# A change to a kernel

A Trainium2 kernel in Tile. Each change is traced through the code before it is run; then its result is given, and at the end why.

## The inputs

From the reference program:

~~~python
D_MODEL = 2048
BATCH = 1
SEQ = 512
DEPTH = 1
D_MIX = D_MODEL
GLA_HEADS = 4
GLA_DK = 64
GLA_DV = 128
GLA_GATE_RANK = 16
GLA_GATE_NORMALIZER = 16.0
HGRN_HEADS = 4
HGRN_DK = 128
HGRN_DV = 128
MLA_HEADS = 8
MLA_Q_RANK = 512
MLA_KV_RANK = 512
MLA_NOPE = 128
MLA_ROPE = 64
MLA_DV = 128
ROPE_THETA = 10000.0
D_FF = -(-8 * D_MODEL // (3 * 256)) * 256
CHUNK = 64
Q_BLOCK = 128
EPS = 1e-6
IN_SIZES = (
    GLA_HEADS * GLA_DK,
    GLA_HEADS * GLA_DK,
    GLA_HEADS * GLA_DV,
    GLA_GATE_RANK,
    GLA_HEADS * GLA_DV,
    HGRN_HEADS * HGRN_DK,
    HGRN_HEADS * HGRN_DK,
    HGRN_HEADS * HGRN_DV,
    HGRN_HEADS * HGRN_DV,
    MLA_Q_RANK,
    MLA_KV_RANK,
    MLA_ROPE,
)
D_IN = sum(IN_SIZES)
kernel_name = "hybrid_gla_hgrn2_mla_sandwich_trunk"
_first_inputs = setup_inputs
_narrow_inputs = setup_inputs
~~~

The reference program's inputs, by name, type and shape:

~~~text
x: float32 [1, 512, 2048]
positions: int32 [1, 512]
attn_pre_norm: float32 [1, 2048]
w_in: float32 [1, 2048, 4688]
gla_gate_w2: float32 [1, 16, 256]
gla_gate_b: float32 [1, 256]
gla_out_norm: float32 [1, 128]
hgrn_lb_logits: float32 [1, 512]
hgrn_out_norm: float32 [1, 128]
mla_q_norm: float32 [1, 512]
mla_wq_b: float32 [1, 512, 1536]
mla_kv_norm: float32 [1, 512]
mla_wkv_b: float32 [1, 512, 2048]
mla_out_norm: float32 [1, 1024]
w_out: float32 [1, 2048, 2048]
attn_post_norm: float32 [1, 2048]
ffn_pre_norm: float32 [1, 2048]
w_gate: float32 [1, 2048, 5632]
w_up: float32 [1, 2048, 5632]
w_down: float32 [1, 5632, 2048]
ffn_post_norm: float32 [1, 2048]
~~~

## The kernel

This version passes the check below. Parts that the changes do not touch are left out, as marked.

~~~python
from contextlib import ExitStack
import numpy as np
import concourse.bass as bass
import concourse.tile as tile
from concourse import mybir
F32 = mybir.dt.float32
F32R = mybir.dt.float32r
I32 = mybir.dt.int32
U8 = mybir.dt.uint8
AF = mybir.ActivationFunctionType
ALU = mybir.AluOpType
PSUM = bass.MemoryType.PSUM
P = 128
S = 512
D = 2048
KT = D // P
DFF = 5632
FT = DFF // P
EPS = 1e-6
NTT = S // P
NU = 62
NMIX = 17
NEXT = 24
NLAST = 4
NWS, NWH, NWL = 3, 2, 2
LEVELS = (64, 32, 16, 8, 4, 2, 1)
O_GQ, O_GK, O_GV, O_GLOW, O_GOUT = 0, 256, 512, 1024, 1040
O_HQ, O_HF, O_HI, O_HOUT = 1552, 2064, 2576, 3088
O_QC, O_KVC, O_KPE = 3600, 4112, 4624
C_PRE, C_POST, C_FFN = 0, 16, 32
C_MQ, C_MKV, C_MO = 48, 52, 56
C_GO, C_HO, C_LB, C_GB = 64, 65, 66, 70
C_INVF, C_SGN = 72, 73
NCC = 74
TWO_PI = 2.0 * np.pi
M23 = float(1.5 * 2 ** 23)
M34 = float(1.5 * 2 ** 34)
def _bits12(v):
    m, e = np.frexp(v)
    return float(np.ldexp(np.floor(m * 4096.0), e - 12))
CW1 = _bits12(TWO_PI)
CW2 = _bits12(TWO_PI - CW1)
CW3 = float(np.float32(TWO_PI - CW1 - CW2))
class Net:
    def __init__(self, tc, t, out):
        self.tc = tc
        self.nc = tc.nc
        self.t = t
        self.out = out
        self.uid = 0
    def nm(self, s):
        self.uid += 1
        return f"{s}{self.uid}"
    def u(self, dt=F32):
        return self.U.tile([P, 512], dt, tag="u", name=self.nm("u"))
    def mx(self, dt=F32):
        return self.M.tile([P, 512], dt, tag="m", name=self.nm("m"))
    def sm(self, n=4, dt=F32):
        return self.C.tile([P, 8], dt, tag="small", name=self.nm("sm"), bufs=24)[:, :n]
    def acc(self):
        return self.PA.tile([P, 512], F32, tag="acc", name=self.nm("acc"))
    def aux(self):
        return self.PX.tile([P, 512], F32, tag="aux", name=self.nm("aux"))
    def hp(self, off=40000):
        return self.tc.high_priority(off)
    def wsplit(self, src, n=1024):
        nc = self.nc
        with self.hp():
            st = self.R.tile([P, 1024], F32, tag="ws", name=self.nm("ws"), bufs=NWS)[:, :n]
            nc.sync.dma_start(st, src)
            h = self.R.tile([P, 1024], F32R, tag="wh", name=self.nm("wh"), bufs=NWH)[:, :n]
            nc.scalar.activation(h, st, AF.Copy)
            lo = self.R.tile([P, 1024], F32R, tag="wl", name=self.nm("wl"), bufs=NWL)[:, :n]
            nc.vector.tensor_tensor(lo, st, h, op=ALU.subtract)
        return h, lo
    def mm3(self, ps, ah, al, bh, bl, start, stop):
        mm = self.nc.tensor.matmul
        mm(ps, lhsT=ah, rhs=bh, start=start, stop=False)
        mm(ps, lhsT=ah, rhs=bl, start=False, stop=False)
        mm(ps, lhsT=al, rhs=bh, start=False, stop=stop)
    def split(self, src, hi=None, lo=None, alloc=None):
        alloc = alloc or self.u
        hi = alloc(F32R) if hi is None else hi
        lo = alloc(F32R) if lo is None else lo
        self.nc.scalar.activation(hi, src, AF.Copy)
        self.nc.vector.tensor_tensor(lo, src, hi, op=ALU.subtract)
        return hi, lo
    def gemm_fm(self, w, blk, xs, evac, ps=None):
        nk = len(xs)
        ps = ps or [self.acc(), self.acc()]
        for kc in range(nk // 4):
            wh, wl = self.wsplit(w[blk, kc])
# ... lines 93 to 98 left out
        with self.hp():
            for c in range(2):
                evac(c, ps[c])
    def gemm_tm(self, w, blk, xs, evac):
        nk = len(xs)
        ps = [self.acc() for _ in range(NTT)]
        for kc in range(nk // 2):
            wh, wl = self.wsplit(w[blk, kc])
            for k2 in range(2):
                k = kc * 2 + k2
                xh, xl = xs[k]
                ws = slice(k2 * 512, (k2 + 1) * 512)
                for tt in range(NTT):
                    ts = slice(tt * P, (tt + 1) * P)
                    self.mm3(ps[tt], xh[:, ts], xl[:, ts], wh[:, ws], wl[:, ws],
                             k == 0, k == nk - 1)
        with self.hp():
            for tt in range(NTT):
                evac(tt, ps[tt])
    def rstd(self, ss, n, cols):
        nc = self.nc
        v = self.sm(cols)
        nc.vector.tensor_scalar(v, ss, 1.0 / n, EPS, op0=ALU.mult, op1=ALU.add)
        ii = self.sm(cols, I32)
        nc.vector.tensor_scalar(ii, v.bitcast(I32), 1, None, op0=ALU.logical_shift_right)
        y = self.sm(cols)
        nc.vector.tensor_scalar(y.bitcast(I32), ii, -1.0, 1597463007.0,
                                op0=ALU.mult, op1=ALU.add)
        w = self.sm(cols)
        for _ in range(3):
            nc.vector.tensor_tensor(w, y, y, op=ALU.mult)
            nc.vector.scalar_tensor_tensor(w, w, -0.5, v, op0=ALU.mult, op1=ALU.mult)
            nc.vector.scalar_tensor_tensor(y, w, 1.5, y, op0=ALU.add, op1=ALU.mult)
        return y
    def colsum(self, sqs, ps=None):
        ps = self.aux()[:, :NTT] if ps is None else ps
        for tt in range(NTT):
            for i, sq in enumerate(sqs):
                self.nc.tensor.matmul(ps[:, tt:tt + 1], lhsT=sq[:, tt * P:(tt + 1) * P],
                                      rhs=self.one, start=i == 0, stop=i == len(sqs) - 1)
        return ps
    def bcast(self, r):
        ps = self.aux()
        for tt in range(NTT):
            self.nc.tensor.matmul(ps[:, tt * P:(tt + 1) * P],
                                  lhsT=r[:, tt:tt + 1].broadcast_to([P, P]),
                                  rhs=self.ident, start=True, stop=True)
        return ps
    def colrms(self, sqs, n):
        return self.rstd(self.colsum(sqs), n, NTT)
    def run(self, ctx):
        tc, nc, t = self.tc, self.nc, self.t
        E = ctx.enter_context
        self.C = E(tc.tile_pool(name="cst", bufs=1))
        self.R = E(tc.tile_pool(name="ring", bufs=1))
        self.U = E(tc.tile_pool(name="uni", bufs=NU))
        self.PA = E(tc.tile_pool(name="pacc", bufs=4, space=PSUM))
        self.PX = E(tc.tile_pool(name="paux", bufs=4, space=PSUM))
        self.consts()
        with tc.tile_pool(name="mix", bufs=NMIX) as self.M:
            c = lambda shape, dt, name: self.M.tile(shape, dt, name=name, bufs=1)
            self.rmask = c([P, 512], F32, "rmask")
# ... lines 161 to 166 left out
        with tc.tile_pool(name="ext", bufs=NEXT, reuse_waits="tile") as self.M:
            self.ffn()
    def consts(self):
        nc, t = self.nc, self.t
        c = lambda shape, dt, name: self.C.tile(shape, dt, name=name)
        self.col = c([P, NCC], F32, "col")
        nc.scalar.dma_start(self.col, t["cols"])
        self.ident = c([P, P], F32, "ident")
        nc.scalar.dma_start(self.ident, t["ident"])
        self.one = c([P, 1], F32, "one")
        nc.gpsimd.memset(self.one, 1.0)
        self.lmask = c([P, 7 * 64], U8, "lmask")
    def g(self, i):
        return self.col[:, i:i + 1]
    def load_xk(self, k):
        nc, t = self.nc, self.t
        with self.hp():
            st = self.mx()
            nc.sync.dma_start(st, t["xT"][k])
            xh, xl = self.u(F32R), self.u(F32R)
            nc.scalar.activation(xh, st, AF.Copy, scale=self.g(C_PRE + k))
            nc.vector.scalar_tensor_tensor(xl, st, self.g(C_PRE + k), xh,
                                           op0=ALU.mult, op1=ALU.subtract)
            self.x.append((xh, xl))
        if k == 0:
            self.xss = st
            nc.scalar.activation(st, st, AF.Square)
        else:
            nc.scalar.activation(st, st, AF.Square)
            (nc.vector if k % 2 else nc.gpsimd).tensor_tensor(self.xss, self.xss, st, op=ALU.add)
    def first_blocks(self, w, evac):
        nc, t = self.nc, self.t
        self.x = []
        ps = [[self.acc(), self.acc()] for _ in range(2)]
        for kc in range(KT // 4):
            for b in range(2):
                if kc == 0 and b == 0:
                    self.load_xk(0)
                wh, wl = self.wsplit(w[b, kc])
                if kc == 0 and b == 0:
                    for k in range(1, 4):
                        self.load_xk(k)
                if b == 1 and kc < 3:
                    for k in range(kc * 4 + 4, kc * 4 + 8):
                        self.load_xk(k)
                for k4 in range(4):
                    k = kc * 4 + k4
                    xh, xl = self.x[k]
                    for c in range(2):
                        sl = slice(k4 * 256 + c * P, k4 * 256 + (c + 1) * P)
                        self.mm3(ps[b][c], wh[:, sl], wl[:, sl], xh, xl, k == 0, k == KT - 1)
        self.rx = self.C.tile([P, NTT], F32, name="rx")
        with self.hp():
            nc.vector.tensor_copy(self.rx, self.colrms([self.xss], D))
            nc.scalar.copy(self.rbx, self.bcast(self.rx))
        for b in range(2):
            for c in range(2):
                evac(c, ps[b][c])
        lm = self.mx(I32)[:, :7 * 64]
        nc.scalar.dma_start(lm, t["lmask"])
        nc.vector.tensor_copy(self.lmask, lm)
        nc.scalar.dma_start(self.rmask, t["rmask"])
        nc.scalar.dma_start(self.causal, t["causal"])
        nc.scalar.dma_start(self.w2[64:80, :], t["w2"])
    def mixer(self):
        nc, t = self.nc, self.t
        wf, wt = t["wf"], t["wt"]
        def scaled(dst, fn=None, mul=None):
            def ev(c, ps):
                o = self.u()
                dst.append(o)
                if mul is None:
                    nc.vector.tensor_tensor(o, ps, self.rbx, op=ALU.mult)
                else:
                    nc.vector.scalar_tensor_tensor(o, ps, mul, self.rbx,
                                                   op0=ALU.mult, op1=ALU.mult)
                if fn is not None:
                    nc.scalar.activation(o, o, fn)
            return ev
        def tokmaj(dst):
            def ev(tt, ps):
                o = self.u()
                dst.append(o)
                nc.scalar.activation(o, ps, AF.Copy, scale=self.rx[:, tt:tt + 1])
            return ev
        hf, hq, hi, gk, gq, gv, gate, qc, kvc = ([] for _ in range(9))
# ... lines 253 to 260 left out
        def hgrn(h):
            k, b = self.hgrn_prep(h, hf[h])
            yield
            yield from self.gla_group(hq[h], k, b, 1.0, [(hi, h, 0, P, 4 + h)], done)
        def gla(p):
            b = self.gla_prep(p, kpe)
            yield
            yield from self.gla_group(gq[p], gk[p], b, 1.0 / 16.0,
                                      [(gv, 2 * p, 0, 64, 2 * p),
                                       (gv, 2 * p + 1, 64, 128, 2 * p + 1)], done)
        def weave(*gens):
            gens = list(gens)
            while gens:
                for g in list(gens):
                    if next(g, 0) == 0:
                        gens.remove(g)
# ... lines 277 to 297 left out
        def finish():
            for idx, o, r in done:
                gain = self.g(C_GO if idx < 4 else C_HO)
                sg = gates[idx]
                nc.vector.tensor_tensor(sg, self.bcast(r), sg, op=ALU.mult)
                nc.vector.scalar_tensor_tensor(sg, o, gain, sg, op0=ALU.mult, op1=ALU.mult)
                y[idx] = sg
# ... lines 305 to 307 left out
    def prep_lb(self):
        nc = self.nc
        lg = self.col[:, C_LB:C_LB + 4]
        c = lambda n: self.C.tile([P, 4], F32, name=n)
# ... lines 312 to 321 left out
        nc.scalar.activation(self.lbc, lb, AF.Ln, scale=-1.0, bias=1.0)
        nc.vector.tensor_scalar(self.lbn, self.lba, -1.0, None, op0=ALU.mult)
    def softlog(self, src, bias=0.0):
        nc = self.nc
        l = self.mx()
        nc.scalar.activation(l, src, AF.Abs, bias=bias)
        nc.scalar.activation(l, l, AF.Exp, scale=-1.0)
        nc.scalar.activation(l, l, AF.Ln, bias=1.0)
        return l
    def scan(self, lg):
        b = self.mx()
        self.nc.vector.tensor_tensor_scan(b, self.rmask, lg, 0.0, op0=ALU.mult, op1=ALU.add)
        return b
    def hgrn_prep(self, h, x):
        nc = self.nc
        l = self.softlog(x)
        nc.vector.scalar_tensor_tensor(x, x, 0.0, l, op0=ALU.min, op1=ALU.subtract)
        nc.vector.tensor_scalar(x, x, self.lbc[:, h:h + 1], None, op0=ALU.add)
        l2 = self.softlog(x, self.lbn[:, h:h + 1])
        nc.vector.scalar_tensor_tensor(l, x, self.lba[:, h:h + 1], l2, op0=ALU.max, op1=ALU.add)
        b = self.scan(l)
        nc.scalar.activation(x, l, AF.Exp)
        nc.vector.tensor_scalar(x, x, -1.0, 1.0, op0=ALU.mult, op1=ALU.add)
        return x, b
    def low80(self):
        nc, t = self.nc, self.t
        ps = self.acc()
        for kc in range(2):
            wh, wl = self.wsplit(t["w80"][kc], 640)
            for k8 in range(8):
                k = kc * 8 + k8
                sl = slice(k8 * 80, (k8 + 1) * 80)
                self.mm3(ps[:80, :], wh[:, sl], wl[:, sl], *self.x[k], k == 0, k == KT - 1)
        o = self.u()
        with self.hp():
            nc.vector.tensor_tensor(o[:80], ps[:80], self.rbx[:80], op=ALU.mult)
        return o
    def gla_prep(self, p, low):
        nc = self.nc
        ps = self.aux()
        nc.tensor.matmul(ps, lhsT=self.w2[64:80, p * P:(p + 1) * P], rhs=low[64:80, :],
                         start=True, stop=True)
        z = self.mx()
        nc.scalar.activation(z, ps, AF.Identity, bias=self.g(C_GB + p))
        l = self.softlog(z)
        nc.vector.scalar_tensor_tensor(z, z, 0.0, l, op0=ALU.min, op1=ALU.subtract)
        return self.scan(z)
    def gla_group(self, q, k, b, esc, heads, done):
# ... lines 370 to 372 left out
        A = []
        for (_, _, p0, p1, _) in heads:
# ... lines 375 to 385 left out
        for li, s in enumerate(LEVELS):
# ... lines 387 to 401 left out
            qt = self.M.tile([P, 256], F32, tag="qt", name=self.nm("qt"), bufs=4)
# ... lines 403 to 420 left out
        nc.scalar.activation(e, b, AF.Exp, scale=esc)
# ... lines 422 to 432 left out
        ps = self.aux()
# ... lines 434 to 437 left out
        ps = self.aux()
# ... lines 439 to 442 left out
        st = self.mx()
# ... lines 444 to 451 left out
        for hi, (v, vh, p0, p1, idx) in enumerate(heads):
# ... lines 453 to 466 left out
        rs = self.rstd(pss, P, NTT * nh)
        for hi, (idx, o) in enumerate(res):
            done.append((idx, o, rs[:, hi * NTT:(hi + 1) * NTT]))
    def rope_tables(self):
# ... lines 471 to 473 left out
        V = nc.vector
# ... lines 475 to 487 left out
        nc.scalar.activation(self.sinT, r, AF.Sin, scale=self.g(C_SGN))
        nc.scalar.activation(r, r, AF.Sin, scale=0.5)
        nc.scalar.activation(r, r, AF.Square)
        V.tensor_scalar(self.cosT, r, -2.0, 1.0, op0=ALU.mult, op1=ALU.add)
    def rope(self, x, p1, y):
        nc = self.nc
        xs = self.mx()
        for b in range(0, p1, 64):
            nc.scalar.copy(xs[b:b + 32], x[b + 32:b + 64])
            nc.scalar.copy(xs[b + 32:b + 64], x[b:b + 32])
        nc.gpsimd.tensor_tensor(xs[:p1], xs[:p1], self.sinT[:p1], op=ALU.mult)
        nc.vector.tensor_tensor(y[:p1], x[:p1], self.cosT[:p1], op=ALU.mult)
        nc.vector.tensor_tensor(y[:p1], y[:p1], xs[:p1], op=ALU.add)
    def rope_k(self, low):
        nc = self.nc
        y = self.mx()
        self.rope(low, 64, y)
        nc.scalar.copy(y[64:128], y[0:64])
        self.split(y, self.kph, self.kpl)
    def lat_norm(self, xs, c0):
        nc = self.nc
        sqs = []
        for x in xs:
            sq = self.mx()
            nc.scalar.activation(sq, x, AF.Square)
            sqs.append(sq)
        ps = self.bcast(self.colrms(sqs, 512))
        for i, x in enumerate(xs):
            nc.vector.scalar_tensor_tensor(x, x, self.g(c0 + i), ps, op0=ALU.mult, op1=ALU.mult)
    def mla(self, qn, kvn, y):
        nc, t = self.nc, self.t
        mm = nc.tensor.matmul
        scale = (128 + 64) ** -0.5
        ssum = self.u()
# ... lines 522 to 526 left out
                def ev_v(tt, ps):
                    o = self.u()
                    nc.scalar.copy(o, ps)
                    v.append(o)
# ... lines 531 to 579 left out
        def transp(s, nk):
            pt = self.aux()
            for c in range(0, nk, P):
                nc.tensor.transpose(pt[:, c:c + P], s[:, c:c + P], self.ident)
            pT = self.mx()
            nc.scalar.copy(pT[:, :nk], pt[:, :nk])
            return pT
        po = None
        def pv(h, tt, pT):
            nonlocal po
            ts = slice(tt * P, (tt + 1) * P)
            if tt == 0:
                po = self.aux()
            v = vs[h // 4]
            for kt in range(tt + 1):
                mm(po[:, ts], lhsT=v[kt][:, (h % 4) * P:(h % 4 + 1) * P],
                   rhs=pT[:, kt * P:(kt + 1) * P], start=kt == 0, stop=kt == tt)
            if tt < NTT - 1:
                return
            gain = self.g(C_MO + h)
            hi, lo = self.u(F32R), self.u(F32R)
            nc.scalar.activation(hi, po, AF.Copy, scale=gain)
            nc.vector.scalar_tensor_tensor(lo, po, gain, hi, op0=ALU.mult, op1=ALU.subtract)
            y[8 + h] = (hi, lo)
            if h == 0:
                nc.scalar.activation(ssum, po, AF.Square)
            else:
                sq = self.mx()
                nc.scalar.activation(sq, po, AF.Square)
                nc.gpsimd.tensor_tensor(ssum, ssum, sq, op=ALU.add)
# ... lines 610 to 612 left out
        su, pu = {}, {}
        NUN = 8 * NTT
        for i in range(NUN + 3):
            if i < NUN:
                su[i] = scores(i // NTT, i % NTT)
            if i % NTT == 1 and i // NTT + 2 < 8:
                prep(i // NTT + 2)
            if i == 26:
                self.wout_pre(y)
            j = i - 2
            if 0 <= j < NUN:
                pu[j] = transp(su.pop(j), (j % NTT + 1) * P)
            j = i - 3
            if j >= 0:
                pv(j // NTT, j % NTT, pu.pop(j))
        self.rbm = self.u()
        nc.scalar.copy(self.rbm, self.bcast(self.colrms([ssum], 1024)))
    def wout_chunk(self, y, b, kc, ps, ts=slice(0, S)):
        wh, wl = self.wsplit(self.t["wo"][b, kc])
        for k4 in range(4):
            k = kc * 4 + k4
            yh, yl = y[k]
            for c in range(2):
                sl = slice(k4 * 256 + c * P, k4 * 256 + (c + 1) * P)
                self.mm3(ps[c][:, ts], wh[:, sl], wl[:, sl], yh[:, ts], yl[:, ts],
                         k % 8 == 0, k % 8 == 7)
    def wout_pre(self, y):
        for i in range(8):
            y[i] = self.split(y[i])
        self.wps = {}
        for b in range(2):
            self.wps[b] = [self.acc(), self.acc()]
            for kc in range(2):
                self.wout_chunk(y, b, kc, self.wps[b])
    def wout(self, y):
        nc, t = self.nc, self.t
        self.ms, self.xr = [], []
        mss = self.mx()
        def evac(b, p1, p2, ts=slice(0, S), first=True):
            for c in range(2):
                k = 2 * b + c
                if first:
                    self.ms.append(self.u())
                m = self.ms[k][:, ts]
                nc.vector.tensor_tensor(m, p2[c][:, ts], self.rbm[:, ts], op=ALU.mult)
                nc.vector.tensor_tensor(m, m, p1[c][:, ts], op=ALU.add)
                if k == 0:
                    nc.scalar.activation(mss, m, AF.Square)
                else:
                    sq = self.mx()[:, ts]
                    nc.scalar.activation(sq, m, AF.Square)
                    (nc.vector if k > 11 else nc.gpsimd).tensor_tensor(
                        mss[:, ts], mss[:, ts], sq, op=ALU.add)
        def loadx(k):
            x = self.u() if k < 10 else self.mx()
            nc.sync.dma_start(x, t["xT"][k])
            self.xr.append(x)
        p2 = {b: [self.aux(), self.aux()] for b in range(2)}
        for kc in range(2, 4):
            for b in range(2):
                self.wout_chunk(y, b, kc, p2[b])
        with self.hp():
            for b in range(2):
                evac(b, self.wps[b], p2[b])
        for b in range(2, 7):
            p1, p2 = [self.acc(), self.acc()], [self.aux(), self.aux()]
            for kc in range(4):
                self.wout_chunk(y, b, kc, (p1, p2)[kc // 2])
            for k in range(3 * (b - 2), min(16, 3 * (b - 2) + 4 if b == 6 else 3 * (b - 1))):
                loadx(k)
            with self.hp():
                evac(b, p1, p2)
        p1, p2 = [self.acc(), self.acc()], [self.aux(), self.aux()]
        halves = (slice(0, 256), slice(256, 512))
        self.us = []
        rm = self.mx()
        ss = self.mx()
        for hf, ts in enumerate(halves):
            for kc in range(4):
                self.wout_chunk(y, 7, kc, (p1, p2)[kc // 2], ts)
            with self.hp():
                evac(7, p1, p2, ts, hf == 0)
                ps = self.aux()
                for i, tt in enumerate((2 * hf, 2 * hf + 1)):
                    nc.tensor.matmul(ps[:, i:i + 1], lhsT=mss[:, tt * P:(tt + 1) * P],
                                     rhs=self.one, start=True, stop=True)
                r = self.rstd(ps[:, :2], D, 2)
                pb = self.aux()
                for i in range(2):
                    nc.tensor.matmul(pb[:, i * P:(i + 1) * P],
                                     lhsT=r[:, i:i + 1].broadcast_to([P, P]),
                                     rhs=self.ident, start=True, stop=True)
                nc.scalar.copy(rm[:, ts], pb[:, :256])
            for k in range(KT):
                m, x = self.ms[k][:, ts], self.xr[k][:, ts]
                nc.vector.scalar_tensor_tensor(m, m, self.g(C_POST + k), rm[:, ts],
                                               op0=ALU.mult, op1=ALU.mult)
                (nc.gpsimd if k % 2 else nc.vector).tensor_tensor(x, x, m, op=ALU.add)
                if hf == 0:
                    self.us.append((self.u(F32R), self.u(F32R)))
                uh, ul = self.us[k][0][:, ts], self.us[k][1][:, ts]
                gf = self.g(C_FFN + k)
                nc.scalar.activation(uh, x, AF.Copy, scale=gf)
                nc.vector.scalar_tensor_tensor(ul, x, gf, uh, op0=ALU.mult, op1=ALU.subtract)
                if k == 0:
                    nc.scalar.activation(ss[:, ts], x, AF.Square)
                else:
                    sq = self.mx()[:, ts]
                    nc.scalar.activation(sq, x, AF.Square)
                    nc.gpsimd.tensor_tensor(ss[:, ts], ss[:, ts], sq, op=ALU.add)
        self.hs = []
        self.r2 = self.C.tile([P, 512], F32, name="r2")
        self.ffn_block(0, halves)
        nc.scalar.copy(self.r2, self.bcast(self.colrms([ss], D)))
        self.ffn_evac(0)
        self.x2d = t["x2d"]
        for kq in range(4):
            for tt in range(NTT):
                ps = self.aux()
                for k4 in range(4):
                    nc.tensor.transpose(ps[:, k4 * P:(k4 + 1) * P],
                                        self.xr[kq * 4 + k4][:, tt * P:(tt + 1) * P], self.ident)
                o = self.mx()
                nc.scalar.copy(o, ps)
                nc.scalar.dma_start(self.x2d[tt, kq], o)
    def ffn_block(self, b, tss=(slice(0, S),)):
        al = self.aux if b % 2 else self.acc
        self.pgu = pg, pu = [al(), al()], [al(), al()]
        for ts in tss:
            for kc in range(4):
                for w, ps in ((self.t["wg"], pg), (self.t["wu"], pu)):
                    wh, wl = self.wsplit(w[b, kc])
                    for k4 in range(4):
                        k = kc * 4 + k4
                        uh, ul = self.us[k]
                        for c in range(2):
                            sl = slice(k4 * 256 + c * P, k4 * 256 + (c + 1) * P)
                            self.mm3(ps[c][:, ts], wh[:, sl], wl[:, sl], uh[:, ts], ul[:, ts],
                                     k == 0, k == KT - 1)
    def ffn_evac(self, b):
        nc = self.nc
        pg, pu = self.pgu
        with self.hp():
            for c in range(2):
                h = self.u() if len(self.hs) < NU - 34 else self.mx()
                g = self.mx()
                nc.vector.tensor_tensor(g, pg[c], self.r2, op=ALU.mult)
                nc.scalar.activation(g, g, AF.Silu)
                nc.vector.tensor_tensor(h, pu[c], self.r2, op=ALU.mult)
                nc.vector.tensor_tensor(h, h, g, op=ALU.mult)
                self.hs.append(h)
    def ffn(self):
        nc, t = self.nc, self.t
        for b in range(1, DFF // 256):
            self.ffn_block(b)
            self.ffn_evac(b)
        hs = self.hs
        del self.us
        gr = [self.u() for _ in range(4)]
        for i in range(4):
            nc.scalar.dma_start(gr[i], t["grow"][:, i * 512:(i + 1) * 512].broadcast_to([P, 512]))
        x2 = {}
        for tt in range(NTT):
            for c in range(4):
                x2[tt, c] = self.u()
                nc.scalar.dma_start(x2[tt, c], self.x2d[tt, c])
        fg, ssc = {}, {}
        def evac(p, tt, ps):
            if p == 0:
                ssc[tt] = self.C.tile([P, 4], F32, name=f"ssc{tt}")
            for c in range(2):
                cc = p * 2 + c
                f = self.u()
                nc.scalar.activation(f, ps[c], AF.Square, accum_out=ssc[tt][:, cc:cc + 1])
                nc.vector.tensor_tensor(f, ps[c], gr[cc], op=ALU.mult)
                fg[tt, cc] = f
        for p in range(2):
            ps = {tt: (self.acc(), self.aux()) for tt in range(NTT)}
            nlast = NLAST if p else 0
            for k in range(FT - nlast):
                wh, wl = self.wsplit(t["wd"][p, k])
                with self.hp():
                    hh, hl = self.split(hs[k])
                for tt in range(NTT):
                    ts = slice(tt * P, (tt + 1) * P)
                    for c in range(2):
                        cs = slice(c * 512, (c + 1) * 512)
                        self.mm3(ps[tt][c], hh[:, ts], hl[:, ts], wh[:, cs], wl[:, cs],
                                 k == 0, k == FT - 1)
            if not p:
                for tt in range(NTT):
                    evac(p, tt, ps[tt])
                continue
            last = []
            for k in range(FT - nlast, FT):
                with self.hp():
                    st = self.R.tile([P, 1024], F32, tag="ws", name=self.nm("ws"), bufs=NWS)
                    nc.sync.dma_start(st, t["wd"][p, k])
                    last.append((self.split(hs[k]), [self.split(st[:, :512]),
                                                     self.split(st[:, 512:])]))
            for tt in range(NTT):
                ts = slice(tt * P, (tt + 1) * P)
                for i, ((hh, hl), w) in enumerate(last):
                    for c in range(2):
                        self.mm3(ps[tt][c], hh[:, ts], hl[:, ts], *w[c], False, i == nlast - 1)
                evac(p, tt, ps[tt])
                ss = self.sm(1)
                nc.vector.reduce_sum(ss, ssc[tt], axis=mybir.AxisListType.X)
                r = self.rstd(ss, D, 1)
                for cc in range(4):
                    nc.vector.scalar_tensor_tensor(fg[tt, cc], fg[tt, cc], r, x2[tt, cc],
                                                   op0=ALU.mult, op1=ALU.add)
                    nc.sync.dma_start(self.out[tt * P:(tt + 1) * P, cc * 512:(cc + 1) * 512],
                                      fg[tt, cc])
def _fm(w, cols=None):
    if cols is not None:
        w = w[:, cols]
    k, n = w.shape
    return np.ascontiguousarray(
        w.reshape(k // 512, 4, P, n // 256, 256).transpose(3, 0, 2, 1, 4)
    ).reshape(n // 256, k // 512, P, 1024)
def _tm(w, cols):
    w = w[:, cols]
    k, n = w.shape
    return np.ascontiguousarray(
        w.reshape(k // 256, 2, P, n // 512, 512).transpose(3, 0, 2, 1, 4)
    ).reshape(n // 512, k // 256, P, 1024)
def _r(a, n):
    return np.arange(a, a + n)
def _layout(i):
    f = {k: np.asarray(v) for k, v in i.items()}
    a = {}
    a["xT"] = np.ascontiguousarray(
        f["x"][0].T).reshape(KT, P, S)
    w = f["w_in"][0]
    a["wf"] = _fm(w, np.concatenate([
        _r(O_HF, 512), _r(O_HQ, 512), _r(O_GK, 256), _r(O_GQ, 256), _r(O_GOUT, 512),
        _r(O_HOUT, 512), _r(O_QC, 512), _r(O_KVC, 512)]))
    a["wt"] = _tm(w, np.concatenate([_r(O_HI, 512), _r(O_GV, 512)]))
    a["w80"] = np.ascontiguousarray(
        w[:, np.concatenate([_r(O_KPE, 64), _r(O_GLOW, 16)])]
        .reshape(2, 8, P, 80).transpose(0, 2, 1, 3)).reshape(2, P, 640)
    q = f["mla_wq_b"][0]
    kv = f["mla_wkv_b"][0]
    a["wqr"] = np.ascontiguousarray(
        q[:, np.concatenate([_r(192 * h + 128, 64) for h in range(8)])]
        .reshape(4, P, 4, P).transpose(2, 1, 0, 3)).reshape(4, P, 512)
    a["wqk"] = _fm(np.concatenate(
        [m[:, c] for h in range(8) for m, c in ((q, _r(192 * h, 128)), (kv, _r(256 * h, 128)))],
        axis=1))
    a["wkvv"] = _tm(kv, np.concatenate([_r(256 * h + 128, 128) for h in range(8)]))
    a["wo"] = _fm(f["w_out"][0])
    a["wg"] = _fm(f["w_gate"][0])
    a["wu"] = _fm(f["w_up"][0])
    a["wd"] = np.ascontiguousarray(
        f["w_down"][0].reshape(FT, P, 2, 1024).transpose(2, 0, 1, 3))
    a["w2"] = np.ascontiguousarray(f["gla_gate_w2"][0])
    a["pos"] = np.ascontiguousarray(f["positions"].reshape(1, S))
    a["grow"] = np.ascontiguousarray(f["ffn_post_norm"].reshape(1, D))
    T = lambda n: f[n][0].reshape(-1, P).T
    invf = np.float32(10000.0) ** (-np.arange(0, 64, 2, dtype=np.float32) / np.float32(64.0))
    sgn = np.where(np.arange(P) % 64 < 32, -1.0, 1.0).astype(np.float32)
    a["cols"] = np.ascontiguousarray(np.concatenate([
        T("attn_pre_norm"), T("attn_post_norm"), T("ffn_pre_norm"), T("mla_q_norm"),
        T("mla_kv_norm"), T("mla_out_norm"), T("gla_out_norm"), T("hgrn_out_norm"),
        T("hgrn_lb_logits"), T("gla_gate_b"), np.tile(invf, 4)[:, None], sgn[:, None]], axis=1))
# ... lines 879 to 887 left out
def kernel(**inputs):
# ... lines 889 to 892 left out
    t = {n: nc.dram_tensor(n + "_in", v.shape, mybir.dt.from_np(v.dtype),
                           kind="ExternalInput").ap() for n, v in arrays.items()}
    t["x2d"] = nc.dram_tensor("x2d", (4, 4, P, 512), F32, kind="Internal").ap()
    out = nc.dram_tensor("out_y", (S, D), F32, kind="ExternalOutput").ap()
# ... lines 897 to 901 left out
~~~

## The check

Each version is built for the chip and then run in the instruction-level simulator with its race detector on. The run must end, and the outputs must be finite and agree with the reference within bounds. A version can fail by a data race, a semaphore race, a deadlock, NaN or inf, wrong values, a read of memory that it has not written, or a refusal by the build. The simulator fills memory that was never written with NaN and refuses most reads of bytes that still belong to an earlier tile. Tile gives a tile its slot at its first write; tiles of one tag take their slots in the order in which the code first writes them, while other ready work may be reordered; a deadlock over slots is found when the kernel is built. The race detector takes semaphore waits and drains, with what follows from them, as order. Queue order serves between TensorE's matmuls and transposes, except in the row-tile case below; on another engine it does not order a compute instruction's write after an earlier compute instruction's read, whatever the distance. It also counts as data races, when nothing orders them, two engines on one PSUM bank and 32-partition quadrant, reads included; two matmuls from different row tiles of one tiling mode into one bank and quadrant; and two Pool instructions in which different Q7 cores both read or both write the same 16 partitions, the cores being counted from each operand's start partition. A wait on an engine's compute instruction covers its earlier compute instructions. Most reads of SBUF or PSUM bytes last written under another tensor's name are refused, padding included.

## Change 1, to the kernel above

~~~diff
--- before.py
+++ after.py
@@ -18,11 +18,14 @@
 FT = DFF // P
 EPS = 1e-6
 NTT = S // P
-NU = 62
+NU = 60
 NMIX = 17
 NEXT = 24
-NLAST = 4
-NWS, NWH, NWL = 3, 2, 2
+NLAST = 6
+NBA = 5
+XLOAD = {2: range(5), 3: range(5, 10), 4: range(10, 16)}
+NWARM = 10
+NWS, NWH, NWL = 3, 5, 5
 LEVELS = (64, 32, 16, 8, 4, 2, 1)
 O_GQ, O_GK, O_GV, O_GLOW, O_GOUT = 0, 256, 512, 1024, 1040
 O_HQ, O_HF, O_HI, O_HOUT = 1552, 2064, 2576, 3088
@@ -41,6 +44,13 @@
 CW1 = _bits12(TWO_PI)
 CW2 = _bits12(TWO_PI - CW1)
 CW3 = float(np.float32(TWO_PI - CW1 - CW2))
+class Halves:
+    def __init__(self, t):
+        self.t = t
+    def __getitem__(self, i):
+        i = i[1]
+        o = i.start // 512 * 512
+        return self.t[i.start // 512][:, i.start - o:i.stop - o]
 class Net:
     def __init__(self, tc, t, out):
         self.tc = tc
@@ -63,16 +73,25 @@
         return self.PX.tile([P, 512], F32, tag="aux", name=self.nm("aux"))
     def hp(self, off=40000):
         return self.tc.high_priority(off)
-    def wsplit(self, src, n=1024):
+    def wsplit(self, src, n=1024, pool=0):
         nc = self.nc
         with self.hp():
             st = self.R.tile([P, 1024], F32, tag="ws", name=self.nm("ws"), bufs=NWS)[:, :n]
             nc.sync.dma_start(st, src)
-            h = self.R.tile([P, 1024], F32R, tag="wh", name=self.nm("wh"), bufs=NWH)[:, :n]
-            nc.scalar.activation(h, st, AF.Copy)
-            lo = self.R.tile([P, 1024], F32R, tag="wl", name=self.nm("wl"), bufs=NWL)[:, :n]
-            nc.vector.tensor_tensor(lo, st, h, op=ALU.subtract)
-        return h, lo
+            hs, ls = [], []
+            for c in range(0, n, 512):
+                d = min(512, n - c)
+                h = self.R.tile([P, 512], F32R, tag="wh", name=self.nm("wh"), bufs=NWH)[:, :d]
+                nc.scalar.activation(h, st[:, c:c + d], AF.Copy)
+                lo = self.R.tile([P, 512], F32R, tag="wl", name=self.nm("wl"), bufs=NWL)[:, :d]
+                v = d - (pool if c else 0)
+                nc.vector.tensor_tensor(lo[:, :v], st[:, c:c + v], h[:, :v], op=ALU.subtract)
+                if v < d:
+                    nc.gpsimd.tensor_tensor(lo[:, v:], st[:, c + v:c + d], h[:, v:],
+                                            op=ALU.subtract)
+                hs.append(h)
+                ls.append(lo)
+        return Halves(hs), Halves(ls)
     def mm3(self, ps, ah, al, bh, bl, start, stop):
         mm = self.nc.tensor.matmul
         mm(ps, lhsT=ah, rhs=bh, start=start, stop=False)
@@ -115,8 +134,9 @@
         with self.hp():
             for tt in range(NTT):
                 evac(tt, ps[tt])
-    def rstd(self, ss, n, cols):
+    def rstd(self, ss, n, cols, eng=None):
         nc = self.nc
+        eng = eng or nc.vector
         v = self.sm(cols)
         nc.vector.tensor_scalar(v, ss, 1.0 / n, EPS, op0=ALU.mult, op1=ALU.add)
         ii = self.sm(cols, I32)
@@ -126,9 +146,9 @@
                                 op0=ALU.mult, op1=ALU.add)
         w = self.sm(cols)
         for _ in range(3):
-            nc.vector.tensor_tensor(w, y, y, op=ALU.mult)
-            nc.vector.scalar_tensor_tensor(w, w, -0.5, v, op0=ALU.mult, op1=ALU.mult)
-            nc.vector.scalar_tensor_tensor(y, w, 1.5, y, op0=ALU.add, op1=ALU.mult)
+            eng.tensor_tensor(w, y, y, op=ALU.mult)
+            eng.scalar_tensor_tensor(w, w, -0.5, v, op0=ALU.mult, op1=ALU.mult)
+            eng.scalar_tensor_tensor(y, w, 1.5, y, op0=ALU.add, op1=ALU.mult)
         return y
     def colsum(self, sqs, ps=None):
         ps = self.aux()[:, :NTT] if ps is None else ps
@@ -154,6 +174,7 @@
         self.U = E(tc.tile_pool(name="uni", bufs=NU))
         self.PA = E(tc.tile_pool(name="pacc", bufs=4, space=PSUM))
         self.PX = E(tc.tile_pool(name="paux", bufs=4, space=PSUM))
+        nc.scalar.preload_act_table_set("natural_log_exp_and_others")
         self.consts()
         with tc.tile_pool(name="mix", bufs=NMIX) as self.M:
             c = lambda shape, dt, name: self.M.tile(shape, dt, name=name, bufs=1)
@@ -197,6 +218,11 @@
     def first_blocks(self, w, evac):
         nc, t = self.nc, self.t
         self.x = []
+        wz = self.mx(F32R)
+        nc.vector.memset(wz.bitcast(F32), 0.0)
+        wp = self.aux()
+        for i in range(NWARM):
+            nc.tensor.matmul(wp, lhsT=wz[:, :P], rhs=wz, start=True, stop=True)
         ps = [[self.acc(), self.acc()] for _ in range(2)]
         for kc in range(KT // 4):
             for b in range(2):
@@ -346,11 +372,11 @@
     def low80(self):
         nc, t = self.nc, self.t
         ps = self.acc()
-        for kc in range(2):
-            wh, wl = self.wsplit(t["w80"][kc], 640)
-            for k8 in range(8):
-                k = kc * 8 + k8
-                sl = slice(k8 * 80, (k8 + 1) * 80)
+        for kc in range(4):
+            wh, wl = self.wsplit(t["w80"][kc], 320)
+            for k4 in range(4):
+                k = kc * 4 + k4
+                sl = slice(k4 * 80, (k4 + 1) * 80)
                 self.mm3(ps[:80, :], wh[:, sl], wl[:, sl], *self.x[k], k == 0, k == KT - 1)
         o = self.u()
         with self.hp():
@@ -625,8 +651,7 @@
             j = i - 3
             if j >= 0:
                 pv(j // NTT, j % NTT, pu.pop(j))
-        self.rbm = self.u()
-        nc.scalar.copy(self.rbm, self.bcast(self.colrms([ssum], 1024)))
+        self.ssum = ssum
     def wout_chunk(self, y, b, kc, ps, ts=slice(0, S)):
         wh, wl = self.wsplit(self.t["wo"][b, kc])
         for k4 in range(4):
@@ -645,7 +670,7 @@
             for kc in range(2):
                 self.wout_chunk(y, b, kc, self.wps[b])
     def wout(self, y):
-        nc, t = self.nc, self.t
+        tc, nc, t = self.tc, self.nc, self.t
         self.ms, self.xr = [], []
         mss = self.mx()
         def evac(b, p1, p2, ts=slice(0, S), first=True):
@@ -664,7 +689,7 @@
                     (nc.vector if k > 11 else nc.gpsimd).tensor_tensor(
                         mss[:, ts], mss[:, ts], sq, op=ALU.add)
         def loadx(k):
-            x = self.u() if k < 10 else self.mx()
+            x = self.u() if k < 8 else self.mx()
             nc.sync.dma_start(x, t["xT"][k])
             self.xr.append(x)
         p2 = {b: [self.aux(), self.aux()] for b in range(2)}
@@ -673,82 +698,192 @@
                 self.wout_chunk(y, b, kc, p2[b])
         with self.hp():
             for b in range(2):
-                evac(b, self.wps[b], p2[b])
-        for b in range(2, 7):
+                for c in range(2):
+                    m, q = self.u(), self.mx()
+                    nc.scalar.copy(m, self.wps[b][c])
+                    nc.vector.tensor_copy(q, p2[b][c])
+                    self.ms.append(m)
+                    p2[b][c] = q
+        self.rbm = self.u()
+        nc.scalar.copy(self.rbm, self.bcast(self.colrms([self.ssum], 1024)))
+        for b in range(2):
+            for c in range(2):
+                k = 2 * b + c
+                m, q = self.ms[k], p2[b][c]
+                nc.gpsimd.tensor_tensor(q, q, self.rbm, op=ALU.mult)
+                nc.gpsimd.tensor_tensor(m, m, q, op=ALU.add)
+                sq = mss if k == 0 else q
+                nc.scalar.activation(sq, m, AF.Square)
+                if k:
+                    nc.gpsimd.tensor_tensor(mss, mss, sq, op=ALU.add)
+        for b in range(2, NBA):
             p1, p2 = [self.acc(), self.acc()], [self.aux(), self.aux()]
             for kc in range(4):
                 self.wout_chunk(y, b, kc, (p1, p2)[kc // 2])
-            for k in range(3 * (b - 2), min(16, 3 * (b - 2) + 4 if b == 6 else 3 * (b - 1))):
+            for k in XLOAD[b]:
                 loadx(k)
             with self.hp():
                 evac(b, p1, p2)
-        p1, p2 = [self.acc(), self.acc()], [self.aux(), self.aux()]
-        halves = (slice(0, 256), slice(256, 512))
-        self.us = []
-        rm = self.mx()
-        ss = self.mx()
-        for hf, ts in enumerate(halves):
+        with tc.manual_schedule(engines={mybir.EngineType.PE, mybir.EngineType.DVE,
+                                         mybir.EngineType.Activation, mybir.EngineType.Pool}):
+            self.bridge(y, mss)
+        with self.hp():
+            ss = self.sm(4)
+            nc.vector.reduce_sum(ss, self.ss2.rearrange("p (t k) -> p t k", t=NTT),
+                                 axis=mybir.AxisListType.X)
+            nc.scalar.copy(self.r2, self.bcast(self.rstd(ss, D, NTT)))
+        self.ffn_evac(0)
+    def bridge(self, y, mss):
+        nc, t = self.nc, self.t
+        H = (slice(0, 256), slice(256, 512))
+        self.us, self.hs = [], []
+        self.r2 = self.C.tile([P, 512], F32, name="r2")
+        ss = self.C.tile([P, 16], F32, name="ss2")
+        ps, rs, rm, sqs = {}, {}, {}, {}
+        self.x2d = t["x2d"]
+        def wout_mm(b, kc, hf):
+            def f(wh, wl):
+                if kc % 2 == 0:
+                    al = self.aux if kc else self.acc
+                    ps[b, hf, kc // 2] = al()[:, :256], al()[:, :256]
+                p = ps[b, hf, kc // 2]
+                for k4 in range(4):
+                    k = kc * 4 + k4
+                    yh, yl = y[k]
+                    for c in range(2):
+                        sl = slice(k4 * 256 + c * P, k4 * 256 + (c + 1) * P)
+                        self.mm3(p[c], wh[:, sl], wl[:, sl], yh[:, H[hf]], yl[:, H[hf]],
+                                 k % 8 == 0, k % 8 == 7)
+            return f
+        def evac(b, hf):
+            if hf == 0:
+                self.ms += [self.u(), self.u()]
+            for c in range(2):
+                m = self.ms[2 * b + c][:, H[hf]]
+                nc.vector.tensor_tensor(m, ps[b, hf, 1][c], self.rbm[:, H[hf]], op=ALU.mult)
+                nc.vector.tensor_tensor(m, m, ps[b, hf, 0][c], op=ALU.add)
+            sqs[b, hf] = []
+            sqt = self.mx()
+            for c in range(2):
+                sq = sqt[:, H[c]]
+                nc.scalar.activation(sq, self.ms[2 * b + c][:, H[hf]], AF.Square)
+                sqs[b, hf].append(sq)
+        def colsum(hf):
+            p = self.aux()
+            for i in range(2):
+                tt = 2 * hf + i
+                ws = [mss[:, tt * P:(tt + 1) * P]]
+                ws += [q[:, i * P:(i + 1) * P] for b in range(NBA, 8) for q in sqs[b, hf]]
+                for j, wq in enumerate(ws):
+                    nc.tensor.matmul(p[:, i:i + 1], lhsT=wq, rhs=self.one,
+                                     start=j == 0, stop=j == len(ws) - 1)
+            rs[hf] = p[:, :2]
+        def rstd(hf):
+            rs[hf] = self.rstd(rs[hf], D, 2, nc.gpsimd)
+        def bcast(hf):
+            p = self.aux()
+            for i in range(2):
+                nc.tensor.matmul(p[:, i * P:(i + 1) * P],
+                                 lhsT=rs[hf][:, i:i + 1].broadcast_to([P, P]),
+                                 rhs=self.ident, start=True, stop=True)
+            rs[hf] = p[:, :256]
+        def rmcopy(hf):
+            if hf == 0:
+                rm[2] = self.mx()
+            rm[hf] = rm[2][:, H[hf]]
+            nc.scalar.copy(rm[hf], rs[hf])
+        def xk(hf, k):
+            ts = H[hf]
+            m, x = self.ms[k][:, ts], self.xr[k][:, ts]
+            nc.vector.scalar_tensor_tensor(m, m, self.g(C_POST + k), rm[hf],
+                                           op0=ALU.mult, op1=ALU.mult)
+            nc.gpsimd.tensor_tensor(x, x, m, op=ALU.add)
+        def uk(hf, k):
+            ts = H[hf]
+            x = self.xr[k][:, ts]
+            if hf == 0:
+                self.us.append((self.u(F32R), self.u(F32R)))
+            uh, ul = self.us[k][0][:, ts], self.us[k][1][:, ts]
+            gf = self.g(C_FFN + k)
+            nc.scalar.activation(uh, x, AF.Copy, scale=gf)
+            nc.vector.scalar_tensor_tensor(ul, x, gf, uh, op0=ALU.mult, op1=ALU.subtract)
+        trp = {}
+        def tr(kq, tt):
+            p = trp[kq, tt] = self.aux()
+            for k4 in range(4):
+                nc.tensor.transpose(p[:, k4 * P:(k4 + 1) * P],
+                                    self.xr[kq * 4 + k4][:, tt * P:(tt + 1) * P], self.ident)
+        def trout(kq, tt):
+            p = trp.pop((kq, tt))
+            o, q = self.mx(), self.mx()
+            nc.vector.tensor_copy(o, p)
+            nc.sync.dma_start(self.x2d[tt, kq], o)
+            nc.scalar.activation(q, p, AF.Square, accum_out=ss[:, 4 * tt + kq:4 * tt + kq + 1])
+        pf = {}
+        def ffn_mm(w, kc, hf):
+            def f(wh, wl):
+                if w not in pf:
+                    al = self.aux if w else self.acc
+                    pf[w] = al(), al()
+                for k4 in range(4):
+                    k = kc * 4 + k4
+                    uh, ul = self.us[k]
+                    for c in range(2):
+                        sl = slice(k4 * 256 + c * P, k4 * 256 + (c + 1) * P)
+                        self.mm3(pf[w][c][:, H[hf]], wh[:, sl], wl[:, sl],
+                                 uh[:, H[hf]], ul[:, H[hf]], k == 0, k == KT - 1)
+            return f
+        items = [(t["wo"][b, kc], wout_mm(b, kc, hf))
+                 for hf in range(2) for b in range(NBA, 8) for kc in range(4)]
+        items += [(t[("wg", "wu")[w]][0, kc], ffn_mm(w, kc, hf))
+                  for hf in range(2) for kc in range(4) for w in range(2)]
+        nb = 4 * (8 - NBA)
+        pre, post = {}, {}
+        def at(d, i, f, *args):
+            d.setdefault(i, []).append((f, args))
+        for hf in range(2):
+            o = hf * nb
+            for b in range(NBA, 8):
+                at(pre, o + 4 * (b - NBA) + 5, evac, b, hf)
+            o += nb
+            at(post, o + 1, colsum, hf)
+            at(pre, o + 3, rstd, hf)
+            at(post, o + 4, bcast, hf)
+            at(pre, o + 6, rmcopy, hf)
+            for k in range(KT):
+                at(pre, o + 7 + k // 2, uk, hf, k)
+                at(pre, o + 6 + k // 2, xk, hf, k)
+        TRS = {0: [(0, 0)], 1: [(0, 1)], 2: [(1, 0)], 3: [(1, 1)], 4: [(2, 0)], 5: [(2, 1)],
+               6: [(3, 0)], 7: [(3, 1)], 8: [(0, 2)], 9: [(0, 3)], 10: [(1, 2), (1, 3)],
+               11: [(2, 2)], 12: [(2, 3), (3, 2)], 13: [(3, 3)]}
+        for i, v in TRS.items():
+            for z in v:
+                at(post, 2 * nb + 2 + i, tr, *z)
+                at(pre, 2 * nb + 3 + i, trout, *z)
+        w = self.wsplit(items[0][0])
+        for i in range(len(items) + 1):
+            for f, args in sorted(pre.get(i, ()), key=lambda v: v[0] is not rmcopy):
+                f(*args)
+            if i == len(items):
+                break
+            nxt = self.wsplit(items[i + 1][0], 1024, 256) if i + 1 < len(items) else None
+            items[i][1](*w)
+            for f, args in post.get(i, ()):
+                f(*args)
+            w = nxt
+        self.ss2 = ss
+        self.pgu = pf[0], pf[1]
+    def ffn_block(self, b):
+        pg, pu = [self.acc(), self.acc()], [self.aux(), self.aux()]
+        self.pgu = pg, pu
+        for w, ps in ((self.t["wg"], pg), (self.t["wu"], pu)):
             for kc in range(4):
-                self.wout_chunk(y, 7, kc, (p1, p2)[kc // 2], ts)
-            with self.hp():
-                evac(7, p1, p2, ts, hf == 0)
-                ps = self.aux()
-                for i, tt in enumerate((2 * hf, 2 * hf + 1)):
-                    nc.tensor.matmul(ps[:, i:i + 1], lhsT=mss[:, tt * P:(tt + 1) * P],
-                                     rhs=self.one, start=True, stop=True)
-                r = self.rstd(ps[:, :2], D, 2)
-                pb = self.aux()
-                for i in range(2):
-                    nc.tensor.matmul(pb[:, i * P:(i + 1) * P],
-                                     lhsT=r[:, i:i + 1].broadcast_to([P, P]),
-                                     rhs=self.ident, start=True, stop=True)
-                nc.scalar.copy(rm[:, ts], pb[:, :256])
-            for k in range(KT):
-                m, x = self.ms[k][:, ts], self.xr[k][:, ts]
-                nc.vector.scalar_tensor_tensor(m, m, self.g(C_POST + k), rm[:, ts],
-                                               op0=ALU.mult, op1=ALU.mult)
-                (nc.gpsimd if k % 2 else nc.vector).tensor_tensor(x, x, m, op=ALU.add)
-                if hf == 0:
-                    self.us.append((self.u(F32R), self.u(F32R)))
-                uh, ul = self.us[k][0][:, ts], self.us[k][1][:, ts]
-                gf = self.g(C_FFN + k)
-                nc.scalar.activation(uh, x, AF.Copy, scale=gf)
-                nc.vector.scalar_tensor_tensor(ul, x, gf, uh, op0=ALU.mult, op1=ALU.subtract)
-                if k == 0:
-                    nc.scalar.activation(ss[:, ts], x, AF.Square)
-                else:
-                    sq = self.mx()[:, ts]
-                    nc.scalar.activation(sq, x, AF.Square)
-                    nc.gpsimd.tensor_tensor(ss[:, ts], ss[:, ts], sq, op=ALU.add)
-        self.hs = []
-        self.r2 = self.C.tile([P, 512], F32, name="r2")
-        self.ffn_block(0, halves)
-        nc.scalar.copy(self.r2, self.bcast(self.colrms([ss], D)))
-        self.ffn_evac(0)
-        self.x2d = t["x2d"]
-        for kq in range(4):
-            for tt in range(NTT):
-                ps = self.aux()
+                wh, wl = self.wsplit(w[b, kc])
                 for k4 in range(4):
-                    nc.tensor.transpose(ps[:, k4 * P:(k4 + 1) * P],
-                                        self.xr[kq * 4 + k4][:, tt * P:(tt + 1) * P], self.ident)
-                o = self.mx()
-                nc.scalar.copy(o, ps)
-                nc.scalar.dma_start(self.x2d[tt, kq], o)
-    def ffn_block(self, b, tss=(slice(0, S),)):
-        al = self.aux if b % 2 else self.acc
-        self.pgu = pg, pu = [al(), al()], [al(), al()]
-        for ts in tss:
-            for kc in range(4):
-                for w, ps in ((self.t["wg"], pg), (self.t["wu"], pu)):
-                    wh, wl = self.wsplit(w[b, kc])
-                    for k4 in range(4):
-                        k = kc * 4 + k4
-                        uh, ul = self.us[k]
-                        for c in range(2):
-                            sl = slice(k4 * 256 + c * P, k4 * 256 + (c + 1) * P)
-                            self.mm3(ps[c][:, ts], wh[:, sl], wl[:, sl], uh[:, ts], ul[:, ts],
-                                     k == 0, k == KT - 1)
+                    k = kc * 4 + k4
+                    for c in range(2):
+                        sl = slice(k4 * 256 + c * P, k4 * 256 + (c + 1) * P)
+                        self.mm3(ps[c], wh[:, sl], wl[:, sl], *self.us[k], k == 0, k == KT - 1)
     def ffn_evac(self, b):
         nc = self.nc
         pg, pu = self.pgu
@@ -768,14 +903,15 @@
             self.ffn_evac(b)
         hs = self.hs
         del self.us
-        gr = [self.u() for _ in range(4)]
-        for i in range(4):
-            nc.scalar.dma_start(gr[i], t["grow"][:, i * 512:(i + 1) * 512].broadcast_to([P, 512]))
-        x2 = {}
-        for tt in range(NTT):
-            for c in range(4):
-                x2[tt, c] = self.u()
-                nc.scalar.dma_start(x2[tt, c], self.x2d[tt, c])
+        gr, x2 = [], {}
+        def loads():
+            for i in range(4):
+                gr.append(self.u())
+                nc.scalar.dma_start(gr[i], t["grow"][:, i * 512:(i + 1) * 512].broadcast_to([P, 512]))
+            for tt in range(NTT):
+                for c in range(4):
+                    x2[tt, c] = self.u()
+                    nc.scalar.dma_start(x2[tt, c], self.x2d[tt, c])
         fg, ssc = {}, {}
         def evac(p, tt, ps):
             if p == 0:
@@ -792,7 +928,9 @@
             for k in range(FT - nlast):
                 wh, wl = self.wsplit(t["wd"][p, k])
                 with self.hp():
-                    hh, hl = self.split(hs[k])
+                    hh, hl = self.split(hs[k], alloc=self.mx)
+                if p == 0 and k == 8:
+                    loads()
                 for tt in range(NTT):
                     ts = slice(tt * P, (tt + 1) * P)
                     for c in range(2):
@@ -808,7 +946,7 @@
                 with self.hp():
                     st = self.R.tile([P, 1024], F32, tag="ws", name=self.nm("ws"), bufs=NWS)
                     nc.sync.dma_start(st, t["wd"][p, k])
-                    last.append((self.split(hs[k]), [self.split(st[:, :512]),
+                    last.append((self.split(hs[k], alloc=self.mx), [self.split(st[:, :512]),
                                                      self.split(st[:, 512:])]))
             for tt in range(NTT):
                 ts = slice(tt * P, (tt + 1) * P)
@@ -851,7 +989,7 @@
     a["wt"] = _tm(w, np.concatenate([_r(O_HI, 512), _r(O_GV, 512)]))
     a["w80"] = np.ascontiguousarray(
         w[:, np.concatenate([_r(O_KPE, 64), _r(O_GLOW, 16)])]
-        .reshape(2, 8, P, 80).transpose(0, 2, 1, 3)).reshape(2, P, 640)
+        .reshape(4, 4, P, 80).transpose(0, 2, 1, 3)).reshape(4, P, 320)
     q = f["mla_wq_b"][0]
     kv = f["mla_wkv_b"][0]
     a["wqr"] = np.ascontiguousarray(
~~~

### Trace

1. Hunks in order.
 - NU 62→60, NLAST 6, NBA, XLOAD, NWARM; NWH/NWL 5.
 - `Halves` and `wsplit`: tags `wh`/`wl` become [P,512] halves, and part of `lo` may go to Pool.
 - `rstd` takes an engine.
 - An activation-table preload, and warm-up matmuls on a zeroed `m` tile into one `aux` bank.
 - `low80`: four chunks of 320 columns; `w80` reshaped to match.
 - `mla` keeps `ssum`; `wout` evacuates blocks 0 and 1 by copies, then builds `rbm`.
 - New `bridge` under `manual_schedule` for PE, DVE, Activation and Pool; it covers wout blocks 5–7, FFN block 0 and the transposes.
 - `ffn_block` loops by weight; `ffn` loads late and splits `hs` into tag `m`.

2. `Halves`: does a slice ever cross 512? wout slices start at k4*256 + c*128 and have length 128: 0…896, with the cut at 512 on a boundary. `gemm_tm` uses k2*512 to +512, and `wd` uses 0:512 and 512:1024. `low80` ends at 320, inside half 0. Each slice lies in one half. With `pool=256`, the second half splits as lo[:, :256] on DVE and lo[:, 256:] on Pool, so all 512 columns are written. The operands are SBUF. `gemm_fm`'s loop is partly left out.

3. `w80`: reshape(4,4,P,80) with the k4 index gives k = kc*4+k4, matching `self.x[k]`. Shapes are [P,320] on both sides.

4. Warm-up: `nc.vector.memset(wz.bitcast(F32), 0.0)` writes before the matmuls read the same tile. `wp` is finite and unread, and the ten writes come from one engine. `rstd` on Pool: v, ii and y start on DVE, so the PSUM read `rs[hf]` stays on DVE, and Pool only touches `small` SBUF tiles. Pool thus never reads PSUM there. Whether `scalar_tensor_tensor` is accepted on Pool, the Trainium skill does not say.

5. `wout` block 0/1: DVE and ACT read PSUM `p2` and `wps` into SBUF, and Pool then uses q, m and `rbm`, all SBUF. `mss` is written first by `sq = mss if k == 0`. The later `evac` takes b=2..4, so `k == 0` never recurs. XLOAD covers 0–4, 5–9 and 10–15: sixteen tiles, of which k<8 are tag `u`.

6. Bridge timetable, nb=12. hf 0: evac in pre 5, 9, 13; colsum post 13; rstd pre 15; bcast post 16; rmcopy pre 18; xk pre 18–25; uk pre 19–26. hf 1 is 12 later. FFN items 24–31 (hf 0) and 32–39 (hf 1). Item 24 needs us[0..3], written in pre 19 and 20; item 38 needs k 12–15, written in pre 37 and 38. Transposes: (0,2) at post 34 needs xk of k 0–3 in pre 30, 31; (3,3) at post 39 has its trout at pre 40, which runs before `break`. Data order holds.

7. PSUM slots, four `aux`. Item 2 takes two, item 6 two. Item 10 reuses block 5's (evac pre 5), and post 13 colsum takes one of block 6's (evac pre 9). Item 14 takes one of block 6's and one of block 7's (evac pre 13). Post 16 bcast takes the other. Item 25 (`pf[1]`) takes the two freed at pre 21, colsum post 25 and tr post 26 the two freed at pre 25. Post 36 and 38 need two each, and earlier trouts freed them. `acc`: item 8 reuses block 5's, and item 24 block (6,1)'s, freed in pre 21. No slot is asked for before its releaser.

8. Tag `u` in the bridge, NU=60. Is there room for `us`? Held while hf 1 of wout is unfinished: y[0..15] are pairs, `y[i] = self.split(y[i])` and `hi, lo = self.u(F32R), self.u(F32R)`: 32. `rbm`: 1, read until evac(7,1) at pre 25. `ms`: 4 + 6 + 6 = 16, read for hf 1 from pre 30. `xr` k<8: 8, read by transposes later still. Total 57, so 3 slots are free at pre 19.

9. Pre 19 holds uk(0,0), uk(0,1), xk(0,2), xk(0,3), in that append order. `self.us.append((self.u(F32R), self.u(F32R)))` gives four tiles. First writes: uh0 by ACT (58), ul0 by DVE (59), uh1 by ACT (60), ul1 by DVE (61). The 61st must wait for a release.

10. Which tile goes first? y[0..3] are last read by wout b=7, hf=1, kc=0, which is item 20; no ms, xr or rbm tile ends earlier. Item 20 needs its weights. They come from `nxt = self.wsplit(items[i + 1][0], 1024, 256)` at i=19, emitted after pre 19. That call's `lo` subtract is a DVE instruction behind ul1.

11. Can DVE pass ul1? Elsewhere the scheduler may move ready work, and `hp()` in `wsplit` would help. Here `manual_schedule` names DVE, Activation, PE and Pool, and the code hand-orders every pre/post list. If the emitted order is kept, ul1 waits for item 20's matmuls, these wait for `lo`, and `lo` waits behind ul1: a cycle. The earlier version also had 3 free (62−59), but its scheduler could run the hf 1 wout ahead. Pre 20 alone would be fine, since item 20's weights then precede it; only pre 19 is short, by one slot.

12. Could a half be freed early? A tile's release follows all its accessors, and `yh[:, H[hf]]` in hf 1 reads every y tile. No release comes from half use.

13. Tag `m` at pre 19: mss 1, xr 8, rm 1, sqt of (5,1) 1: 11 of 17. Later trout adds pairs, still below.

14. `ffn`: `hs` in u up to 26, plus us 32: 58 of 60. Tail: gr 2 (`gr[0]` and `gr[1]` are last read at p = 0), x2 16, fg 16, weight splits 24: at most 58 of 60. Tag `m` of 24: 18 `hs` leave six for g and splits; the last group holds 6 + 12 = 18. SBUF: ring `wh`+`wl` grow from 16 to 20 KiB, while `uni` shrinks by 4 KiB, so the sum is level.

15. Forecast: arithmetic, PSUM and data order close. The fault is the `u` slot at ul1 for k=1 in hf 0: 61 tiles against 60, with the releaser behind it on DVE. It would be met on every schedule that keeps the manual order, and found at the build as a deadlock. The reservation is how strictly `manual_schedule` holds that order.

Verdict before the run: it deadlocks (chance of passing: 32 in 100).

### Result

The version was refused by the build.

~~~text
ValueError: I-7266: Engine Pool is invalid for TensorScalarPtr instruction. Must be DVE. A scalar_tensor_tensor runs only on the Vector engine (DVE), and the compiler refuses the program. Use nc.vector.scalar_tensor_tensor
  line 729, in wout: self.bridge(y, mss)
  line 866, in bridge: f(*args)
  line 782, in rstd: rs[hf] = self.rstd(rs[hf], D, 2, nc.gpsimd)
  line 150, in rstd: eng.scalar_tensor_tensor(w, w, -0.5, v, op0=ALU.mult, op1=ALU.mult)
~~~

## Trying a fix

The build refuses Pool for `scalar_tensor_tensor`: `bridge` calls `self.rstd(rs[hf], D, 2, nc.gpsimd)`, and the change made the Newton loop use `eng`. Line 150 is the first such call; the next one, which writes `y`, has the same slip. Both must run on `nc.vector`; `eng.tensor_tensor` can stay on Pool, as Pool runs that operation elsewhere, so the change's engine choice survives where it is legal.

The refusal came before the scheduling of slots. Steps 8 to 11 count tag `u` there: 32 for `y`, 1 `rbm`, 16 `ms`, 8 `xr` make 57; pre 19 adds four, 61 against `NU = 60`, with item 20's weight split behind the fourth on DVE. Loading `xr[7]` into tag `m` supplies the missing slot without enlarging a pool.

~~~diff
--- before.py
+++ after.py
@@ -148,6 +148,6 @@
         for _ in range(3):
             eng.tensor_tensor(w, y, y, op=ALU.mult)
-            eng.scalar_tensor_tensor(w, w, -0.5, v, op0=ALU.mult, op1=ALU.mult)
-            eng.scalar_tensor_tensor(y, w, 1.5, y, op0=ALU.add, op1=ALU.mult)
+            nc.vector.scalar_tensor_tensor(w, w, -0.5, v, op0=ALU.mult, op1=ALU.mult)
+            nc.vector.scalar_tensor_tensor(y, w, 1.5, y, op0=ALU.add, op1=ALU.mult)
         return y
     def colsum(self, sqs, ps=None):
@@ -690,5 +690,5 @@
                         mss[:, ts], mss[:, ts], sq, op=ALU.add)
         def loadx(k):
-            x = self.u() if k < 8 else self.mx()
+            x = self.u() if k < 7 else self.mx()
             nc.sync.dma_start(x, t["xT"][k])
             self.xr.append(x)
~~~

No `scalar_tensor_tensor` is left on Pool, and the alternation between Pool and DVE is a chain without a cycle. Tag `u` peaks at 56 + 4 = 60 in pre 19; pre 20 needs 64, but item 20 frees eight and its weights are split before. Tag `m` holds 12 of 17 at pre 19, so transposes still find pairs. Space is unchanged. Remaining risk: left-out lines that hold `m` or `u` tiles, and the nearly full tail of `ffn`. Chance of passing: 70 in 100.

The patched version passed the check.

The pass confirms that the build takes `rstd` once both fused lines are on `nc.vector`. This cures the fault for the check; the patched version was not run on a chip. It gives up part of the change: only `y*y` remains on Pool. "Both must run on `nc.vector`" holds for the opcode, not for the arithmetic. The `k < 7` hunk was not tested alone, so neither the slot deadlock nor the need for that hunk is proven.

## Why change 1 failed

A `scalar_tensor_tensor` is legal on the Vector engine alone; the build's message gives that rule, and it holds wherever the operands live. Before the change, every such line in `rstd` was written as `nc.vector.scalar_tensor_tensor`, so no caller could choose another engine for it.

On a chip. The build refuses this version, so no program exists and nothing reaches a chip.

The trace in hindsight. Step 4 reached the place and left open whether Pool accepts `scalar_tensor_tensor`; step 15 then left the question out of its forecast. Only the memory side, PSUM against SBUF, was tested, so legality of the opcode was in effect assumed.

The printed code gave a warning: the kernel's visible Pool compute was `tensor_tensor`, beside a `memset`, even where work alternated as `(nc.gpsimd if k % 2 else nc.vector).tensor_tensor`, while every printed `scalar_tensor_tensor` was fixed to `nc.vector`. `eng` was the first to move one.

The forecast rested on steps 8 to 11. Their count of 57 held tiles and 61 in pre 19 recounts correctly against 60. The build stopped while `bridge` was being traced, before any schedule on which a slot deadlock could be met, and the patched version frees a slot, so that deadlock was neither shown nor refuted. The verdict was right that the version fails, but not in how.

To carry over. When a change turns a fixed engine into a parameter, check each instruction in the routine for legality on every engine passed in, not only where its operands live. A `scalar_tensor_tensor` given to `nc.gpsimd` is refused while the program is being traced, ahead of any scheduling fault.
